# A change to a kernel

A Trainium2 kernel in raw Bass. Each change is traced through the code before it is run; then its result is given, and at the end why.

## The inputs

From the reference program:

~~~python
D_MODEL = 1024
BATCH = 1
SEQ = 1024
DEPTH = 2
GRID_W = 64
CTX_LEN = 256
HEAD_DIM = 64
BLOCK = 128
EPS = 1e-6
ROPE_BASE = 10000.0
DIFF_HEADS = 4
DIFF_V = 2 * HEAD_DIM
SWA_Q_HEADS = 8
SWA_KV_HEADS = 2
SWA_GROUP = SWA_Q_HEADS // SWA_KV_HEADS
WINDOW = 128
MLA_HEADS = 8
MLA_Q_LORA = 512
MLA_KV_LORA = 256
MLA_NOPE = 64
MLA_ROPE = 32
MLA_QK = MLA_NOPE + MLA_ROPE
MLA_V = 64
NA_HEADS = 8
NA_ROWS_MAX = 8
NA_COLS = 16
D_FF = 4 * D_MODEL
N_EVEN = (DEPTH + 1) // 2
N_ODD = DEPTH // 2
EVEN_SPLITS = (DIFF_HEADS * 2 * HEAD_DIM, DIFF_HEADS * 2 * HEAD_DIM, DIFF_HEADS * DIFF_V,
               SWA_Q_HEADS * HEAD_DIM, SWA_KV_HEADS * HEAD_DIM, SWA_KV_HEADS * HEAD_DIM)
ODD_SPLITS = (MLA_Q_LORA, MLA_KV_LORA, MLA_ROPE,
              NA_HEADS * HEAD_DIM, NA_HEADS * HEAD_DIM, NA_HEADS * HEAD_DIM)
EVEN_IN = sum(EVEN_SPLITS)
ODD_IN = sum(ODD_SPLITS)
MIX_OUT = DIFF_HEADS * DIFF_V + SWA_Q_HEADS * HEAD_DIM
kernel_name = 'hybrid_diffusion_prefix_trunk'
~~~

The reference program's inputs, by name, type and shape:

~~~text
x: float32 [1, 1024, 1024]
c: float32 [1, 1024]
ctx: float32 [1, 256, 1024]
c_ctx: float32 [1024]
ada_w: float32 [2, 1024, 6144]
ada_b: float32 [2, 6144]
norm1_g: float32 [2, 1024]
norm2_g: float32 [2, 1024]
w_out: float32 [2, 1024, 1024]
mlp_w1: float32 [2, 1024, 4096]
mlp_w2: float32 [2, 4096, 1024]
ev_w_in: float32 [1, 1024, 2304]
diff_q_g: float32 [1, 64]
diff_k_g: float32 [1, 64]
diff_lam: float32 [1, 4, 64]
diff_subln_g: float32 [1, 128]
swa_q_g: float32 [1, 64]
swa_k_g: float32 [1, 64]
swa_sink: float32 [1, 8]
od_w_in: float32 [1, 1024, 2336]
mla_qa_g: float32 [1, 512]
mla_kva_g: float32 [1, 256]
mla_wq_up: float32 [1, 512, 768]
mla_wkv_up: float32 [1, 256, 1024]
mla_q_g: float32 [1, 96]
mla_k_g: float32 [1, 96]
na_q_g: float32 [1, 64]
na_k_g: float32 [1, 64]
na_rpb: float32 [1, 8, 15, 31]
~~~

## The kernel

This version passes the check below. Parts that the changes do not touch are left out, as marked.

~~~python
from collections import namedtuple
from contextlib import ExitStack, contextmanager
import math
import numpy as np
import concourse.bass as bass
from concourse import mybir
ALU = mybir.AluOpType
ACT = mybir.ActivationFunctionType
AX = mybir.AxisListType
F32 = mybir.dt.float32
F32R = mybir.dt.float32r
P = 128
D_MODEL = 1024
KT = D_MODEL // P
SEQ = 1024
CTX = 256
TOK = SEQ + CTX
NT = TOK // P
LT = SEQ // P
GRID_W = 64
# ... lines 21 to 27 left out
NEXT_BANK = 5
SBUF_END = 229344
VECTORS, OPENING_VECTORS = 6, 2
SLICE = 4
MLA_HEADS, MLA_QK, MLA_NOPE, MLA_ROPE, MLA_V = 8, 96, 64, 32, 64
MLA_QL, MLA_KVL = 512, 256
NA_HEADS, NA_COLS, NA_ROWS = 8, 16, 8
RPB_R, RPB_C = 2 * NA_ROWS - 1, 2 * NA_COLS - 1
PADW = 2 * GRID_W - 1
def f32(ap):
    return ap.bitcast(F32)
class Phases:
    def __init__(self, nc):
        self.nc, self.before, self.kept = nc, None, []
    @contextmanager
    def phase(self, name, sems):
        st = ExitStack()
        s = namedtuple("Semaphores", sems)(*[st.enter_context(self.nc.semaphore(f"{name}_{n}")) for n in sems.split()])
# ... lines 46 to 48 left out
        self.before = (st, s)
# ... lines 50 to 53 left out
    def end(self):
        with self.nc.Block() as block:
            @block.sync
            def _(sp):
                self.clear_before(sp)
                for sem in self.kept:
                    sp.sem_clear(sem)
        self.before[0].close()
class Ahead:
    def __init__(self, k, st, name, end):
        self.k, self.name, self.end = k, name, end
        self.near, self.far, self.bias, self.tab = [st.enter_context(k.nc.semaphore(f"{name}_{n}")) for n in ("near", "far", "bias", "tab")]
        k.phases.kept += [self.near, self.far, self.bias, self.tab]
    def tile(self, name, shape, dt=F32):
# ... lines 68 to 70 left out
class RowsAhead:
    def __init__(self, k, st, name, layer, first):
        n_tok = TOK if layer == 0 else SEQ
        self.k, self.layer, self.first = k, layer, first
        self.offset = next_free(k.nc) + 8 * n_tok * (KT + FFC // P) + 3 * 8 * KT * P
        self.rows = k.nc.alloc_sbuf_tensor_at(f"{name}_rows", [P, 4, KT // 2 * P], F32, offset=self.offset)
        self.loaded = st.enter_context(k.nc.semaphore(f"{name}_loaded"))
        k.phases.kept.append(self.loaded)
# ... lines 79 to 84 stand in the diff
        self.loader, self.bias_loader, self.table, self.sink = loader, bias, table, sink
        self.mtab = self.tile("mtab", [P, 6, P])
        self.sinks = self.tile("sinks", [P, NA_HEADS]) if sink is not None else None
        self.q, self.k_ = self.tile("q", [2 * HD, 1, TOK], F32R), self.tile("k", [2 * HD, 1, TOK], F32R)
        self.q_ext, self.k_ext = self.tile("qe", [HD + 1, TOK], F32R), self.tile("ke", [HD + 1, TOK], F32R)
        if bias is not None:
            self.raw, self.rawT = self.tile("br", [P, 2 * NA_ROWS - 2, GRID_W]), self.tile("brT", [P, NA_ROWS - 1, P])
    def load(self, sp):
        if self.sink is not None:
            sp.dma_start(self.sinks[:], self.sink.unsqueeze(0).broadcast_to([P, NA_HEADS])).then_inc(self.tab, 16)
        flat = self.table.rearrange("p m c -> p (m c)") if len(self.table.shape) == 3 else self.table
        sp.dma_start(self.mtab[:].rearrange("p m c -> p (m c)")[:, 0:flat.shape[1]], flat).then_inc(self.tab, 16)
        self.loader(sp, 0, 0, (self.q[:], self.k_[:], None, self.q_ext[0:HD], self.k_ext[0:HD]), self.near, self.far)
        if self.bias_loader is not None:
            self.bias_loader(sp, 0, 0, self.raw[:], self.rawT[:], self.bias)
class DiffAhead(Ahead):
    def __init__(self, k, st, name, end):
        super().__init__(k, st, name, end)
        self.q = [self.tile(f"q{m}", [P, TOK], F32R) for m in range(2)]
        self.k0, self.v = self.tile("k0", [P, 2, TOK], F32R), self.tile("v", [P, NT, 2 * HD])
    def load(self, sp):
        k = self.k
        sp.dma_start(f32(self.q[0][:]), k.qkA[0]).then_inc(self.near, 16)
        for part in range(2):
            for half in range(2):
                sp.dma_start(f32(self.k0[half * HD:(half + 1) * HD, part]), k.qkA[8, part * HD:(part + 1) * HD]).then_inc(self.near, 16)
        sp.dma_start(f32(self.q[1][:]), k.qkA[1]).then_inc(self.far, 16)
        sp.dma_start(self.v[:], k.vA.rearrange("(t p) d -> p t d", p=P)[:, :, 0:2 * HD]).then_inc(self.far, 16)
def next_free(nc):
    return -(-nc.sbuf_base // 32) * 32
# ... lines 115 to 135 left out
    before, after = np.where(c >= q, 0, MASKED), np.where(c <= q, 0, MASKED)
# ... lines 137 to 140 left out
    first, last = np.zeros((2, P, P), np.float32)
# ... lines 142 to 146 left out
class Core:
    def __init__(self, nc, st, ins, out):
        self.nc, self.ins, self.out = nc, ins, out
        self.phases = Phases(nc)
        def sb(name, shape, dt=F32):
            return st.enter_context(nc.sbuf_tensor(name, shape, dt))
        self.xT = sb("xT", [P, KT, TOK])
        self.rstd = sb("rstd", [P, TOK])
        self.mods = sb("mods", [P, 2, 6, KT, 2])
        self.cols, self.bcols, self.sil2 = sb("cols", [P, 48]), sb("bcols", [P, 96]), sb("sil2", [P, KT, 2])
        self.ident = sb("ident_sb", [P, P])
        self.ones = sb("ones_sb", [P, P])
        self.identr = sb("identr_sb", [P, P], F32R)
        self.onesr = sb("onesr_sb", [P, P], F32R)
        self.eps = sb("eps_sb", [P, 1])
        self.ps = st.enter_context(nc.psum_tensor("ps", [P, 8, 512], F32))
        def dram(name, shape):
            return nc.dram_tensor(name, shape, F32, kind="Internal").ap()
        self.qkA = dram("qkA", [16, P, TOK])
        self.vA = dram("vA", [TOK, 512])
        self.qkB = dram("qkB", [10, P, TOK])
        self.vB = dram("vB", [TOK, P])
        self.qkC = dram("qkC", [16, 2, MLA_QK, TOK])
        self.vC = dram("vC", [TOK, 512])
        self.qkD = dram("qkD", [16, P, TOK])
        self.vD = dram("vD", [TOK, 512])
        self.hT = [dram(f"hT{i}", [NT, P, 2, KT, P]) for i in range(2)]
# ... lines 174 to 180 stand in the diff
    with k.phases.phase("open", names) as s, ExitStack() as st:
        def sb(name, shape, dt=F32):
            return st.enter_context(nc.sbuf_tensor(name, shape, dt))
        HALF = D_MODEL // 2
# ... lines 185 to 190 stand in the diff
        tmp = sb("siltmp", [P, 16])
        cols, bcols, sil2 = k.cols, k.bcols, k.sil2
        sq, acc = sb("n0_sq", [P, 2, 2, 512]), sb("n0_acc", [P, 2, TOK])
# ... lines 194 to 200 left out
        TB, CB, AB = 0, 4, 6
# ... lines 202 to 208 left out
        with nc.Block() as block:
            @block.sync
            def _(sp):
# ... lines 212 to 218 left out
                for what, n in steps:
# ... lines 220 to 223 left out
                    else:
                        if n >= WB:
# ... lines 226 to 231 stand in the diff
                pe.wait_ge(s.rows, 80)
                pe.transpose(k.ps[:, CB, 0:48], rows[:], k.ident[0:48, 0:48])
# ... lines 234 to 260 left out
                def sums(c):
                    if c == 0:
                        pe.wait_ge(s.xcpA, NT)
                        pe.wait_ge(s.xcpD, NT)
# ... lines 265 to 372 left out
def wait_then_store(sp, sem, value, begun):
    sp.wait_ge(sem, value)
    sp.sem_inc(begun, 1)
class Unit:
    def __init__(self, c0, width, heads=0, gain=None, gain_scale=1.0, rope=False, dst=None, base=0, v=0, v_dst=None,
# ... lines 378 to 384 stand in the diff
    N = len(jobs)
    first_of = [min(n for n in range(N) if jobs[n][0] == t) for t in range(NT)]
    last_of = [max(n for n in range(N) if jobs[n][0] == t) for t in range(NT)]
    head_jobs = [n for n in range(N) if units[jobs[n][1]].heads]
    value_jobs = [n for n in range(N) if units[jobs[n][1]].v]
# ... lines 390 to 393 left out
    slices = [(j, f) for j in range(U) for f in range(KT)]
    RAW, LAG, TB, GC = 6, 2, 4, 512
    MB, AB, ACCS = (3, 3, 2) if vectors and not keeps_h else (4, 7, 1)
    SUMS = 2 if keeps_h else 3
    NW, NG = len(slices), len(vectors) * D_MODEL // GC
# ... lines 399 to 411 left out
    names = ("gains scaled ropec base fmod ht h hs0 hs1 hl0 hl1 wr0 wr1 wr2 wr3 wr4 wr5 whi wlo mm sq red y root ri u w yf hi lo "
             "tr tc qd0 qd1 vc vd0 vd1 tab std rec aacc asum modd m0")
# ... lines 414 to 423 stand in the diff
        qh = sb("qh", [P, 2, 8, 2, HD], F32R)
        stage = sb("stage", [P, 2, 8, P])
        vst = sb("vst", [P, 2, v_width]) if v_width else None
        gain = {j: sb(f"gain{j}", [P, HD]) for j in hu}
        rope_at = next_free(nc)
        rope = sb("rope", [P, 2, NT, HD]) if ropes else None
        turns = {j: sb(f"turns{j}", [P, 2, NT, HD]) for j in hu if ropes}
        w_dram = w_in.rearrange("(f p) n -> f p n", p=P)
        if NG:
            free = nc.alloc_sbuf_tensor_at(f"{name}_aacc", [P, 2, GC], F32, offset=rope_at)
            a_acc = [free[:], k.rstd[:, 0:2 * GC].rearrange("p (w n) -> p w n", w=2)][0:ACCS]
            a_dram = k.ins["ada_w"][layer].rearrange("(k p) (g n) -> g k p n", p=P, n=GC)
            a_group = [j * D_MODEL // GC + y for j in vectors for y in range(D_MODEL // GC)]
        assert ahead_of is None or nc.sbuf_base <= ahead_of.end
# ... lines 438 to 443 stand in the diff
            @block.sync
            def _(sp):
                def fetch_h(t):
                    if t >= 2:
                        sp.wait_ge(s.mm, last_of[t - 2] + 1)
                    sp.dma_start(h_tile(t), h_dram[t]).then_inc(hl[t % 2], 16)
                def store_h(t):
                    sp.wait_ge(s.h, t + 1)
                    sp.dma_start(h_dram[t], h_tile(t)).then_inc(hs[t % 2], 16)
# ... lines 453 to 457 left out
                def store_v(n):
                    t, u, x = jobs[n][0], units[jobs[n][1]], nth_value[n]
                    sp.wait_ge(s.vc, x + 1)
                    sp.dma_start(u.v_dst[t * P:(t + 1) * P], vst[:, x % 2, 0:u.v]).then_inc(vd[x % 2], 16)
                def fetch_vectors(a):
                    x = NW + a
                    if a < RAW:
                        sp.wait_ge(s.wlo, x - RAW + 1)
# ... lines 466 to 481 stand in the diff
                            sp.dma_start(rope[:], k.ins["rope64"]).then_inc(s.ropec, 16)
                    if x == KT and not keeps_h:
                        fetch_h(1)
                for n, (t, j) in enumerate(jobs):
                    if keeps_h and n == first_of[t]:
                        store_h(t)
                    if not keeps_h and n == last_of[t] and t + 2 < NT:
                        fetch_h(t + 2)
                    for m in turned_after(n):
                        store_heads(m)
                    if ahead_of is not None and n == N // 2:
# ... lines 493 to 498 stand in the diff
                    for a in slices_at(n - 1) if n else ():
                        if a + RAW < NG * KT:
                            fetch_vectors(a + RAW)
                for m in rest:
                    store_heads(m)
                for p in range(2):
# ... lines 505 to 507 left out
                    if keeps_h:
                        sp.wait_ge(hs[p], 16 * NT // 2)
            @block.tensor
            def _(pe):
                def products(n):
                    t, j = jobs[n]
                    u = units[j]
                    if n == first_of[t]:
# ... lines 516 to 522 stand in the diff
                        if n - MB in nth_value:
                            pe.wait_ge(s.vc, nth_value[n - MB] + 1)
                    c = slice(u.c0, u.c0 + u.width)
                    o = k.ps[:, n % MB, 0:u.width]
                    for f in range(KT):
                        if t == 0:
                            pe.wait_ge(s.wlo, j * KT + f + 1)
# ... lines 530 to 542 left out
                def vector_sums(g):
                    pe.wait_ge(s.aacc, 2 * (g + 1) * KT)
# ... lines 545 to 563 left out
            def _(act):
                def modulate(t, tiles):
# ... lines 566 to 568 left out
                    for f in tiles:
                        a = nc.scalar.activation(h[:, f], h[:, f], ACT.Identity, scale=k.mods[:, layer, 1, f, w:w + 1],
                                                 bias=k.mods[:, layer, 0, f, w:w + 1])
                    if tiles[-1] == KT - 1:
                        a.then_inc(s.fmod, 1)
                        act.wait_ge(s.fmod, t + 1)
                        if t >= 2:
# ... lines 576 to 585 stand in the diff
                    act.wait_ge(s.mm, n + 1)
                    if x:
                        act.wait_ge(s.red, x)
# ... lines 589 to 609 left out
                    nc.scalar.copy(stage[:, x % 2, 0:u.heads],
                                   k.ps[:, TB + 2 * (x % 2):TB + 2 * (x % 2) + 2].rearrange("p b (g q) -> p (b g) q", q=P)[:, 0:u.heads]).then_inc(s.tc, 1)
                if sums_at is not None:
# ... lines 613 to 621 stand in the diff
                    if t == 0 and j + 1 < U:
                        cut(j + 1)
                    if units[j].v:
                        values(n)
                    if units[j].heads:
# ... lines 627 to 638 left out
            def _(dve):
                def split_h(t):
                    dve.wait_ge(s.ht, t + 1)
                    nc.vector.tensor_tensor(hb[:, t % 2, 1], h[:], f32(hb[:, t % 2, 0]), ALU.subtract).then_inc(s.h, 1)
                def cut(j):
                    for f in range(KT):
                        x, u = j * KT + f, units[j]
                        c = slice(u.c0, u.c0 + u.width)
                        dve.wait_ge(s.whi, x + 1)
                        nc.vector.tensor_tensor(wl[:, f, c], raw[:, x % RAW, 0:u.width], f32(wh[:, f, c]), ALU.subtract).then_inc(s.wlo, 1)
# ... lines 649 to 683 left out
                def inverse(t):
                    if sums_at is not None and t < NT:
                        q = slice(t * P, (t + 1) * P)
                        dve.wait_ge(s.std, t * P // 512 + 1)
# ... lines 688 to 694 stand in the diff
                        dve.wait_ge(s.asum, g - ACCS + 1)
                    for w in range(2):
                        here = a_acc[g % ACCS][:, w]
                        if f == 0:
                            part = nc.vector.tensor_scalar(here, raw[:, x % RAW], k.sil2[:, f, w:w + 1], None, ALU.mult)
# ... lines 700 to 702 left out
                        part.then_inc(s.aacc, 1)
# ... lines 704 to 721 left out
                for n, (t, j) in enumerate(jobs):
                    if t == 0 and j + 1 < U:
                        cut(j + 1)
                    if n == 0:
                        if ropes:
                            dve.wait_ge(s.tab, 3 * len(hu))
                        else:
                            dve.wait_ge(s.gains, 16 * len(hu))
                            scaled = 0
                            for g in hu:
                                if units[g].gain_scale != 1.0:
                                    nc.vector.tensor_scalar(gain[g][:], gain[g][:], units[g].gain_scale, None, ALU.mult).then_inc(s.scaled, 1)
# ... lines 734 to 754 left out
            def _(pool):
# ... lines 756 to 763 left out
                def turning_tables(j, scaled):
                    if units[j].gain_scale != 1.0:
                        nc.gpsimd.tensor_scalar(gain[j][:], gain[j][:], units[j].gain_scale, None, ALU.mult).then_inc(s.scaled, 1)
# ... lines 767 to 784 left out
                if keeps_h:
                    for t in range(1, NT):
                        base(t)
class Rank:
    def __init__(self, col0, rank, extra, rank_gain, w_up, heads_gain, gain_scale, base, values):
# ... lines 790 to 796 stand in the diff
    jobs = [(t, r) for t in range(NT) for r in (0, 1) if r or t < LT]
    N = len(jobs)
    last_of = [max(n for n in range(N) if jobs[n][0] == t) for t in range(NT)]
    first_of = [min(n for n in range(N) if jobs[n][0] == t) for t in range(NT)]
# ... lines 801 to 804 left out
    slices = ([(0, f, False) for f in range(KT)] + [(1, f, False) for f in range(KT)]
              + [(0, f, True) for f in range(RT[0])] + [(1, f, True) for f in range(RT[1])])
    nth_slice = {x: n for n, x in enumerate(slices)}
    RAW, LAG = 3, 2
    IB, LB, UB, TB = (0, 7), 1, 3, 5
    names = ("gains scaled ropec hl0 hl1 wr0 wr1 wr2 whi wlo mm sql rl rli low ah alo at atc up kr kq kb ka ku kc rk kx vc "
             "sqd red y root ri yn w u yf hi lo tr tc qd0 qd1 qd2 qd3 vd")
# ... lines 812 to 823 stand in the diff
        lowT = sb("lowT", [P, 2, MLA_QL // P, P], F32R)
        kr, kturn, ksq = sb("kr", [P, 2, R]), sb("kturn", [P, 3, R]), sb("ksq", [P, R])
# ... lines 826 to 834 left out
        rope = k.rstd[:, 0:2 * NT * R].rearrange("p (c t r) -> p c t r", c=2, t=NT)
        w_dram = w_in.rearrange("(f p) n -> f p n", p=P)
        u_dram = [x.w_up.rearrange("(f p) n -> f p n", p=P) for x in ranks]
# ... lines 838 to 843 stand in the diff
            @block.sync
            def _(sp):
                def fetch_h(t):
                    if t >= 2:
                        sp.wait_ge(s.mm, last_of[t - 2] + 1)
# ... lines 849 to 856 stand in the diff
                    t, r = jobs[n]
                    for b in range(4):
                        sp.wait_ge(s.tc, batch(n, b))
                        dst = k.qkC[ranks[r].base + 2 * b:ranks[r].base + 2 * b + 2].rearrange("h a r q -> r (h a) q")
                        sp.dma_start(dst[:, :, t * P:(t + 1) * P], stage[:, b]).then_inc(qd[b], 16)
                def store_v(n):
# ... lines 863 to 872 stand in the diff
                        sp.dma_start(rope, k.ins["rope32"]).then_inc(s.ropec, 16)
                        k.phases.clear_before(sp)
                    if x == KT:
                        fetch_h(1)
# ... lines 877 to 888 left out
            @block.tensor
            def _(pe):
# ... lines 891 to 897 stand in the diff
                            pe.wait_ge(s.kr, nth_value[n - 2] + 1)
                    o = k.ps[:, IB[n % 2], 0:ranks[r].width]
                    for f in range(KT):
                        if t == 0:
                            pe.wait_ge(s.wlo, nth_slice[r, f, False] + 1)
# ... lines 903 to 915 left out
                def up_products(n):
# ... lines 917 to 922 left out
                    if t == 0:
                        pe.wait_ge(s.wlo, nth_slice[r, RT[r] - 1, True] + 1)
# ... lines 925 to 952 left out
                        up_products(n)
            @block.scalar
# ... lines 955 to 961 stand in the diff
                    x = ranks[jobs[n][1]]
                    act.wait_ge(s.mm, n + 1)
# ... lines 964 to 1042 left out
            def _(dve):
                def cut(x):
                    r, f, up = slices[x]
                    dve.wait_ge(s.whi, x + 1)
                    hi, lo = (uh[r][:, f], ul[r][:, f]) if up else (wh[r][:, f], wl[r][:, f])
                    nc.vector.tensor_tensor(lo, raw[:, x % RAW, 0:ranks[r].up if up else ranks[r].width], f32(hi),
                                            ALU.subtract).then_inc(s.wlo, 1)
# ... lines 1050 to 1066 left out
                def heads(n):
# ... lines 1068 to 1070 left out
                    src = (ups.rearrange("p (h d) -> p h d", d=MLA_NOPE + MLA_V)[:, :, 0:w] if values
# ... lines 1072 to 1077 left out
                    nc.vector.tensor_tensor(y[:, :, 0:w], src, rs[:].unsqueeze(2).broadcast_to([P, H, w]), ALU.mult).then_inc(s.y, 1)
# ... lines 1079 to 1138 left out
class BiasSpread:
    NAMES = "zero rows rowsR wide wideR turned bias"
    HR = NA_HEADS * RPB_R
    def __init__(self, k, rpb):
        self.k, self.rpb = k, rpb
# ... lines 1144 to 1177 left out
class Piece:
    def __init__(self, q, runs, masks=(), bias=None):
        self.q, self.masks, self.bias = q, masks, bias
        self.tiles, self.mm, col = [], [], 0
        for key, n in runs:
            for c in range(0, n, P):
                self.tiles.append(((key + c) // P, min(P, n - c)))
            while n:
                m = min(n, 512 - col % 512)
                if self.mm and self.mm[-1][0] + self.mm[-1][2] == col and self.mm[-1][1] + self.mm[-1][2] == key and col % 512:
                    self.mm[-1] = (self.mm[-1][0], self.mm[-1][1], self.mm[-1][2] + m)
                else:
                    self.mm.append((col, key, m))
                col, key, n = col + m, key + m, n - m
        self.width = col
# ... lines 1193 to 1214 left out
class Step:
    def __init__(self, block, key, q, n, first, last):
        self.block, self.key, self.q, self.n, self.first, self.last = block, key, q, n, first, last
# ... lines 1218 to 1229 left out
def attend(k, name, pieces, heads, load_head, parts, split, v_width, mix, mix_col, sink=None, bias=None, beside=None, ahead=None, ahead_of=None, rows_of=None):
# ... lines 1231 to 1236 left out
    V, NU, BLOCKS = 2 * NS, 2 * NQ, 2 * NB
    three = parts == "three"
    PT, LAG = 4, 3 if split else 2
# ... lines 1240 to 1243 left out
    EB, OB, TB = 5, 6, 7
# ... lines 1245 to 1247 left out
    place = [V] * NU
# ... lines 1249 to 1251 left out
        place[u] = min(first_step[b] - 3, following - max(1, NS // NQ))
# ... lines 1253 to 1267 left out
    with k.phases.phase(name, names) as s, ExitStack() as st:
        def sb(nm, shape, dt=F32):
            return st.enter_context(nc.sbuf_tensor(f"{name}_{nm}", shape, dt))
# ... lines 1271 to 1294 left out
        if bias is not None:
            BR, ND = 2 * NA_ROWS - 2, NA_ROWS - 1
            raw = [ahead.raw, sb("br", [P, BR, GRID_W])]
# ... lines 1298 to 1309 left out
        def near_loaded(eng, i, p):
            if p or ahead is None:
                eng.wait_ge(s.ld0 if p == 0 else s.ld1, i * 16 * near + 16 * near)
            elif isinstance(i, int) and i == 0:
                eng.wait_ge(ahead.near, 16 * near)
            else:
                eng.wait_ge(s.ld0, i * 16 * near)
        def far_loaded(eng, i, p):
            if p or ahead is None:
                eng.wait_ge(s.lf0 if p == 0 else s.lf1, i * 16 * far + 16 * far)
            elif isinstance(i, int) and i == 0:
                eng.wait_ge(ahead.far, 16 * (far - 1))
                eng.wait_ge(s.lf0, 16)
            else:
                eng.wait_ge(s.lf0, i * 16 * far + 16)
        def bias_loaded(eng, i, p):
            if p:
                eng.wait_ge(s.bl1, i * 6 * 16 + 6 * 16)
# ... lines 1328 to 1660 left out
def stacked_loader(qk, q_base, k_index, v_dram, v_index, v_width, n_q):
    def load(sp, i, p, places, near, far):
        if sp is None:
            return 3, 3
        q_sb, k_sb, v_sb, q_top, k_top = places
        h, kh, vh = i * 2 + p, k_index(i, p), v_index(i, p)
        if q_sb is not None:
            keys(sp, h, kh, q_sb, k_sb, q_top, k_top, near, far)
        if v_sb is not None:
            sp.dma_start(v_sb, v_dram.rearrange("(t p) d -> p t d", p=P)[:, :, bass.ds(vh * v_width, v_width)]).then_inc(far, 16)
# ... lines 1671 to 1678 left out
def parts_loader(k):
    def load(sp, i, p, places, near, far):
        if sp is None:
            return 2, 3
        q_sb, k_sb, v_sb, _, _ = places
        h = i * 2 + p
        one = lambda x: k.qkC[bass.ds(x, 1)].squeeze(0)
        for part, sem in enumerate((near, far)):
            sp.dma_start(f32(q_sb[0:MLA_QK, part, 0:SEQ]), one(h)[part, :, 0:SEQ]).then_inc(sem, 16)
            sp.dma_start(f32(k_sb[0:MLA_QK, part]), one(h + MLA_HEADS)[part]).then_inc(sem, 16)
        sp.dma_start(v_sb, k.vC.rearrange("(t p) d -> p t d", p=P)[:, :, bass.ds(h * MLA_V, MLA_V)]).then_inc(far, 16)
    return load
def bias_loader(k):
    def load(sp, i, p, place, placeT, sem):
        first_row = (i * 2 + p) * RPB_R + 1
        for q in range(2):
            sp.dma_start(place[q * GRID_W:(q + 1) * GRID_W],
                         k.bias[:, bass.ds(first_row - q, 2 * NA_ROWS - 2)]).then_inc(sem, 16)
            for key in range(2):
                first = 1 + q - key
                rows = k.biasT[:, first:first + 2 * NA_ROWS - 2].rearrange("k (d two) h c -> k d two h c", two=2)[:, :, 0]
                sp.dma_start(placeT[key * GRID_W:(key + 1) * GRID_W, :, q * GRID_W:(q + 1) * GRID_W],
                             rows[:, :, bass.ds(i * 2 + p, 1)].squeeze(2)).then_inc(sem, 16)
    return load
def attend_diff(k, name, ins, ahead, rows_of):
    nc = k.nc
    pieces = [Piece(q, [(0, TOK)]) for q in range(LT)] + [Piece(q, [(SEQ, CTX)]) for q in range(LT, NT)]
    NQ, V, PAIRS, DV = NT, 2 * NT, DIFF_HEADS // 2, 2 * HD
    names = "ld0 ld1 lm0 lm1 lf0 lf1 lam lp lr le l1 nl S mx ex r1 c mix T ev pv r0 o st0 st1"
    with k.phases.phase(name, names) as s, ExitStack() as st:
        def sb(nm, shape, dt=F32):
            return st.enter_context(nc.sbuf_tensor(f"{name}_{nm}", shape, dt))
# ... lines 1711 to 1720 left out
        TB, OB = 6, 7
# ... lines 1722 to 1732 left out
        N = PAIRS * V
# ... lines 1734 to 1923 left out
def add_gated(k, dve, layer, gate, n, bank, n_tok):
    for w, a, b in ((0, 0, SEQ), (1, SEQ, n_tok)):
        if b > a:
            x = k.xT[:, bass.ds(n, 1), a:b].squeeze(1)
            ps = k.ps[:, bank:bank + (n_tok + 511) // 512].rearrange("p b c -> p (b c)")[:, a:b]
            ins = k.nc.vector.scalar_tensor_tensor(out=x, in0=ps, scalar=k.mods[:, layer, gate, bass.ds(n, 1), w], in1=x,
                                                   op0=ALU.mult, op1=ALU.add)
    return ins
def layer_end(k, name, layer, n_tok, parts, w_out, w1, w2, ahead, subln=None, following=None):
# ... lines 1933 to 1936 left out
    C, F, U = FF // FFC, FFC // P, FFC // P + KT
    NP, NU = len(parts), len(parts) * KT
# ... lines 1939 to 1962 left out
    with k.phases.phase(name, names) as s, ExitStack() as st:
        def sb(nm, shape, dt=F32):
            return st.enter_context(nc.sbuf_tensor(f"{name}_{nm}", shape, dt))
        hh, hl = sb("hh", [P, KT, n_tok], F32R), sb("hl", [P, KT, n_tok], F32R)
# ... lines 1967 to 1971 left out
        raw = sb("raw", [P, 2, KT, P])
# ... lines 1973 to 1991 left out
        w_dram = w_out.rearrange("(f p) (n c) -> n p f c", p=P, c=P)
# ... lines 1993 to 1998 left out
        def places(e):
# ... lines 2000 to 2006 left out
        with nc.Block() as block:
            @block.sync
            def _(sp):
# ... lines 2010 to 2034 left out
                def chunk(c, first, last):
                    for e in range(U):
# ... lines 2037 to 2040 left out
                        src = w1_dram[bass.ds(c, 1), e].squeeze(0) if e < F else w2_dram[bass.ds(c, 1), e - F].squeeze(0)
# ... lines 2042 to 2057 left out
            def _(pe):
# ... lines 2059 to 2132 left out
                def modulation_sums(c, first):
                    pe.wait_ge(s.aacc, 2 * (c * KT + KT))
# ... lines 2135 to 2197 left out
            def _(act):
# ... lines 2199 to 2205 left out
                def high_rows(t):
                    fs = slice(halves(t)[0], halves(t)[-1] + 1)
                    act.wait_ge(s.T, t + 1)
                    nc.scalar.copy(hh[:, fs, t * P:(t + 1) * P], turned(t)[:, fs]).then_inc(s.hi, 1)
                def high_early(t):
                    fs = slice(early_f[0], early_f[-1] + 1)
                    act.wait_ge(s.TE, t + 1)
                    nc.scalar.copy(hh[:, fs, t * P:(t + 1) * P], turned(t)[:, fs]).then_inc(s.hiE, 1)
                def cut_out(u):
# ... lines 2215 to 2217 left out
                    nc.scalar.copy(w1h[:, u % 2], raw[:, u % 2]).then_inc(s.whi, 1)
# ... lines 2219 to 2229 left out
                def modulate(p, f):
# ... lines 2231 to 2233 left out
                    nc.scalar.activation(here, here, ACT.Identity, scale=k.mods[:, layer, 4, f, m:m + 1],
                                         bias=k.mods[:, layer, 3, f, m:m + 1]).then_inc(s.fm, 1)
                    act.wait_ge(s.fm, p * KT + f + 1)
                    nc.scalar.copy(hh[:, f, c0:c0 + w], here).then_inc(s.hh, 1)
                def cut(c, e, first):
                    wh, _, nf = places(e)
                    act.wait_ge(s.wr0 if e % 2 == 0 else s.wr1, 8 * NU + c * (8 * U) + (e // 2 + 1) * 16)
                    if first and e < 2:
                        act.wait_ge(s.mm, NU - 1 + e)
                    elif waits_for(e) >= 0 or not first:
                        act.wait_ge(s.mm, nth(c, waits_for(e)))
                    nc.scalar.copy(wh[:, e % 2], raw[:, e % 2, 0:nf]).then_inc(s.whi, 1)
# ... lines 2246 to 2312 left out
            def _(dve):
# ... lines 2314 to 2330 left out
                def low_rows(t):
                    dve.wait_ge(s.hi, t + 1)
                    fs, q = slice(halves(t)[0], halves(t)[-1] + 1), slice(t * P, (t + 1) * P)
                    nc.vector.tensor_tensor(hl[:, fs, q], turned(t)[:, fs], f32(hh[:, fs, q]), ALU.subtract).then_inc(s.lo, 1)
                def low_early(t):
                    dve.wait_ge(s.hiE, t + 1)
                    fs, q = slice(early_f[0], early_f[-1] + 1), slice(t * P, (t + 1) * P)
                    nc.vector.tensor_tensor(hl[:, fs, q], turned(t)[:, fs], f32(hh[:, fs, q]), ALU.subtract).then_inc(s.loE, 1)
                def cut_out(u):
                    dve.wait_ge(s.whi, u + 1)
                    nc.vector.tensor_tensor(w1l[:, u % 2], raw[:, u % 2], f32(w1h[:, u % 2]), ALU.subtract).then_inc(s.wlo, 1)
# ... lines 2342 to 2361 left out
                def split(p, f):
# ... lines 2363 to 2365 left out
                    nc.vector.tensor_tensor(hl[:, f, at], here, f32(hh[:, f, at]), ALU.subtract).then_inc(s.h, 1)
                def cut(c, e):
                    wh, wl, nf = places(e)
                    dve.wait_ge(s.whi, nth(c, e))
                    nc.vector.tensor_tensor(wl[:, e % 2], raw[:, e % 2, 0:nf], f32(wh[:, e % 2]), ALU.subtract).then_inc(s.wlo, 1)
# ... lines 2371 to 2412 left out
                def chunk(c, first, last):
                    for e in range(U):
# ... lines 2415 to 2428 left out
                        else:
                            dve.wait_ge(s.mm, nth(c, e))
                            add_gated(k, dve, layer, 5, e - F, SB * (e % 2), n_tok).then_inc(s.x, 1)
# ... lines 2432 to 2444 left out
                def modulation_part(c, f, first):
                    dve.wait_ge(s.aw, 16 * (c * KT + f + 1))
                    if f:
                        dve.wait_ge(s.aacc, 2 * (c * KT + f))
# ... lines 2449 to 2452 left out
                    for w in range(2):
# ... lines 2454 to 2458 left out
                        part.then_inc(s.aacc, 1)
# ... lines 2460 to 2482 left out
def trunk(nc, out, **ins):
    with ExitStack() as st:
        k = Core(nc, st, ins, out)
        ev = ins["ev_w_in"][0]
        load_b = stacked_loader(k.qkB, 0, lambda i, p: 8 + i // 2, k.vB, lambda i, p: i // 2, HD, TOK)
        load_d = stacked_loader(k.qkD, 0, lambda i, p: i * 2 + p + 8, k.vD, lambda i, p: i * 2 + p, HD, SEQ)
        ahead_b = HeadAhead(k, st, "hb", SBUF_END, load_b, ins["wtab"], sink=ins["swa_sink"][0])
# ... lines 2490 to 2503 stand in the diff
               ahead=ahead_b, ahead_of=ahead_a)
        attend_diff(k, "aa", ins, ahead_a, rows_0)
        layer_end(k, "e0", 0, TOK, [(0, 512), (512, 512), (1024, 256)], ins["w_out"][0], ins["mlp_w1"][0], ins["mlp_w2"][0], rows_0,
                  subln=ins["diff_subln_g"][0], following=ins["ada_w"][1])
        od = ins["od_w_in"][0]
# ... lines 2509 to 2519 stand in the diff
               "two", True, HD, k.mix[1], 512, bias=bias_loader(k), ahead=ahead_d, rows_of=rows_1)
        layer_end(k, "e1", 1, SEQ, [(0, 512), (512, 512)], ins["w_out"][1], ins["mlp_w1"][1], ins["mlp_w2"][1], rows_1)
        k.phases.end()
# ... lines 2523 to 2538 left out
~~~

## The check

Each version is built for the chip and then run in the instruction-level simulator with its race detector on. The run must end, and the outputs must be finite and agree with the reference within bounds. A version can fail by a data race, a semaphore race, a deadlock, NaN or inf, wrong values, a read of memory that it has not written, or a refusal by the build. The simulator fills memory that was never written with NaN and refuses most reads of bytes that still belong to an earlier tile.

## Change 1, to the kernel above

~~~diff
--- before.py
+++ after.py
@@ -79,6 +79,21 @@
     def load(self, sp):
         rows = self.k.mix[self.layer].rearrange("(t p) d -> p t d", p=P)
         sp.dma_start(self.rows[:], rows[:, 0:4, self.first * P:(self.first + KT // 2) * P]).then_inc(self.loaded, 16)
+class WeightsAhead:
+    def __init__(self, k, st, name, layer, slices, place, with_h=True):
+        self.k, self.layer, self.slices, self.with_h = k, layer, slices, with_h
+        raw = k.nc.alloc_sbuf_tensor_at(f"{name}_raw", [P, 3072], F32, offset=next_free(k.nc))
+        self.h = k.nc.alloc_sbuf_tensor_at(f"{name}_h", [P, 2 * KT * P], F32, offset=next_free(k.nc) + 12288) if with_h else None
+        self.places = [raw[:, x * place:x * place + src.shape[1]] for x, src in enumerate(slices)]
+        self.loaded = st.enter_context(k.nc.semaphore(f"{name}_loaded"))
+        k.phases.kept.append(self.loaded)
+    def load(self, sp):
+        if self.with_h:
+            sp.dma_start(self.h[:], self.k.hT[self.layer][0].rearrange("p a f q -> p (a f q)")).then_inc(self.loaded, 16)
+        for place, src in zip(self.places, self.slices):
+            sp.dma_start(place, src).then_inc(self.loaded, 16)
+    def wait(self, eng):
+        eng.wait_ge(self.loaded, 16 * (len(self.slices) + self.with_h))
 class HeadAhead(Ahead):
     def __init__(self, k, st, name, end, loader, table, sink=None, bias=None):
         super().__init__(k, st, name, end)
@@ -174,7 +189,7 @@
         self.mix = [dram(f"mix{i}", [TOK, D_MODEL]) for i in range(2)]
         self.bias = dram("rpb_bias", [GRID_W, NA_HEADS * RPB_R, GRID_W])
         self.biasT = dram("rpb_biasT", [GRID_W, RPB_R + 1, NA_HEADS, GRID_W])
-def opening(k):
+def opening(k, next_weights):
     nc, i = k.nc, k.ins
     names = ("consts rows rowsT cols ones neg e1 inv silu sh xin0 xin1 xin2 xin3 xTd xcpA xcpD "
              "aw0 aw1 aw2 ada rowcp colT modd m0 sq acc sum root")
@@ -185,6 +200,7 @@
         HF = HALF // P
         N_HALVES = OPENING_VECTORS * D_MODEL // HALF
         XB, WB = 4, 3
+        sb("ahead", [P, 3072])
         rows = sb("rows", [48, P])
         brows = sb("brows", [96, P])
         sil = sb("sil", [P, 16])
@@ -226,6 +242,7 @@
                             sp.wait_ge(s.ada, n - WB + 1)
                         c = (n % 2) * HALF
                         sp.dma_start(aw[:, n % WB], ada_w[n // 2, :, :, c:c + HALF]).then_inc(aw_sem[n % WB], 16)
+                next_weights.load(sp)
             @block.tensor
             def _(pe):
                 pe.wait_ge(s.consts, 16)
@@ -378,7 +395,7 @@
                  latents=False):
         self.c0, self.width, self.heads, self.gain, self.gain_scale = c0, width, heads, gain, gain_scale
         self.rope, self.dst, self.base, self.v, self.v_dst, self.latents = rope, dst, base, v, v_dst, latents
-def project(k, name, layer, w_in, col0, n_cols, units, keeps_h, sums_at=None, vectors=(), ahead_of=None):
+def project(k, name, layer, w_in, col0, n_cols, units, keeps_h, sums_at=None, vectors=(), ahead_of=None, begun=None, next_weights=None):
     nc = k.nc
     U = len(units)
     jobs = [(t, j) for t in range(NT) for j in range(U) if t < LT or not units[j].latents]
@@ -414,10 +431,10 @@
     with k.phases.phase(name, names) as s, ExitStack() as st:
         def sb(nm, shape, dt=F32):
             return st.enter_context(nc.sbuf_tensor(f"{name}_{nm}", shape, dt))
+        raw = sb("wraw", [P, RAW, 512])
+        hb = sb("hb", [P, 2, 2, KT, P], F32R)
         wh, wl = sb("wh", [P, KT, n_cols], F32R), sb("wl", [P, KT, n_cols], F32R)
-        raw = sb("wraw", [P, RAW, 512])
         h = sb("hfull", [P, KT, P]) if keeps_h else None
-        hb = sb("hb", [P, 2, 2, KT, P], F32R)
         sq, y = sb("sqh", [P, 512]), sb("yh", [P, 2, 512])
         w_, u_ = (sb("w_", [P, 512]), sb("u_", [P, 512])) if ropes else (None, None)
         rs = sb("rsh", [P, 8])
@@ -438,6 +455,20 @@
         h_dram = k.hT[layer].rearrange("t p a f q -> t p (a f q)")
         wr = (s.wr0, s.wr1, s.wr2, s.wr3, s.wr4, s.wr5)
         hs, hl, qd, vd = (s.hs0, s.hs1), (s.hl0, s.hl1), (s.qd0, s.qd1), (s.vd0, s.vd1)
+        def raw_loaded(eng, x):
+            if begun is None:
+                eng.wait_ge(wr[x % RAW], 16 * (x // RAW + 1))
+            elif x < RAW:
+                begun.wait(eng)
+            else:
+                eng.wait_ge(wr[x % RAW], 16 * (x // RAW))
+        def h_loaded(eng, t):
+            if begun is None or t % 2:
+                eng.wait_ge(hl[t % 2], 16 * (t // 2 + 1))
+            elif t == 0:
+                begun.wait(eng)
+            else:
+                eng.wait_ge(hl[0], 16 * (t // 2))
         def h_tile(t):
             return f32(hb[:, t % 2].rearrange("p a f q -> p (a f q)"))
         with nc.Block() as block:
@@ -466,16 +497,17 @@
                     else:
                         sp.wait_ge(s.aacc, 2 * (a - RAW + 1))
                     sp.dma_start(raw[:, x % RAW], a_dram[a_group[a // KT], a % KT]).then_inc(wr[x % RAW], 16)
-                if not keeps_h:
+                if not keeps_h and begun is None:
                     fetch_h(0)
                 for x, (j, f) in enumerate(slices):
                     if x >= RAW:
                         sp.wait_ge(s.wlo, x - RAW + 1)
                     u = units[j]
-                    sp.dma_start(raw[:, x % RAW, 0:u.width], w_dram[f, :, col0 + u.c0:col0 + u.c0 + u.width]).then_inc(wr[x % RAW], 16)
+                    if x >= RAW or begun is None:
+                        sp.dma_start(raw[:, x % RAW, 0:u.width], w_dram[f, :, col0 + u.c0:col0 + u.c0 + u.width]).then_inc(wr[x % RAW], 16)
                     if x == RAW - 1:
                         k.phases.clear_before(sp)
-                    if x == 3:
+                    if x == (3 if begun is None else RAW):
                         for j in hu:
                             sp.dma_start(gain[j][:], units[j].gain.unsqueeze(0).broadcast_to([P, HD])).then_inc(s.gains, 16)
                         if ropes:
@@ -493,6 +525,13 @@
                         ahead_of.load(sp)
                     if units[j].v:
                         store_v(n)
+                    if next_weights is not None and n == first_of[NT - 1] + 1:
+                        sp.wait_ge(s.wlo, NW)
+                        if NG:
+                            sp.wait_ge(s.aacc, 2 * NG * KT)
+                        sp.wait_ge(s.mm, last_of[NT - 2] + 1)
+                        sp.wait_ge(hs[0], 16 * NT // 2)
+                        next_weights.load(sp)
                     if n == U - 1:
                         for a in range(min(RAW, NG * KT)):
                             fetch_vectors(a)
@@ -516,7 +555,7 @@
                         if keeps_h:
                             pe.wait_ge(s.h, t + 1)
                         else:
-                            pe.wait_ge(hl[t % 2], 16 * (t // 2 + 1))
+                            h_loaded(pe, t)
                     if n >= MB:
                         if n - MB in nth_head:
                             pe.wait_ge(s.y, nth_head[n - MB] + 1)
@@ -576,10 +615,10 @@
                             act.wait_ge(s.mm, last_of[t - 2] + 1)
                             act.wait_ge(hs[t % 2], 16 * (t // 2))
                         nc.scalar.copy(hb[:, t % 2, 0], h[:]).then_inc(s.ht, 1)
-                def cut(j):
-                    for f in range(KT):
+                def cut(j, fs=range(KT)):
+                    for f in fs:
                         x, u = j * KT + f, units[j]
-                        act.wait_ge(wr[x % RAW], 16 * (x // RAW + 1))
+                        raw_loaded(act, x)
                         nc.scalar.copy(wh[:, f, u.c0:u.c0 + u.width], raw[:, x % RAW, 0:u.width]).then_inc(s.whi, 1)
                 def squares(n):
                     u, x = units[jobs[n][1]], nth_head[n]
@@ -613,9 +652,11 @@
                     for c, (c0, n) in enumerate(token_chunks(TOK)):
                         nc.scalar.activation(k.rstd[:, c0:c0 + n], k.ps[:, sums_at + c, 0:n], ACT.Sqrt, bias=k.eps[:],
                                              scale=1.0 / D_MODEL).then_inc(s.std, 1)
+                first = range(3 if keeps_h and begun is not None else 0)
+                cut(0, first)
                 if keeps_h:
                     modulate(0, range(KT))
-                cut(0)
+                cut(0, range(len(first), KT))
                 if keeps_h:
                     modulate(1, range(KT // 2))
                 for n, (t, j) in enumerate(jobs):
@@ -688,7 +729,7 @@
                         nc.vector.reciprocal(k.rstd[:, q], k.rstd[:, q]).then_inc(s.rec, 1)
                 def vector_part(a):
                     x, g, f = NW + a, a // KT, a % KT
-                    dve.wait_ge(wr[x % RAW], 16 * (x // RAW + 1))
+                    raw_loaded(dve, x)
                     if f:
                         dve.wait_ge(s.aacc, 2 * a)
                     elif g >= ACCS:
@@ -790,7 +831,7 @@
         self.rank, self.extra, self.col0, self.rank_gain, self.w_up = rank, extra, col0, rank_gain, w_up
         self.heads_gain, self.gain_scale, self.base, self.values = heads_gain, gain_scale, base, values
         self.width, self.up = rank + extra, w_up.shape[1]
-def project_low_rank(k, name, layer, w_in, q, kv):
+def project_low_rank(k, name, layer, w_in, q, kv, begun):
     nc = k.nc
     H, D, R = MLA_HEADS, MLA_QK, MLA_ROPE
     ranks = (q, kv)
@@ -812,12 +853,12 @@
     with k.phases.phase(name, names) as s, ExitStack() as st:
         def sb(nm, shape, dt=F32):
             return st.enter_context(nc.sbuf_tensor(f"{name}_{nm}", shape, dt))
+        raw = sb("raw", [P, RAW, 1024])
+        hb = sb("hb", [P, 2, 2, KT, P], F32R)
         wh = [sb(f"wh{r}", [P, KT, x.width], F32R) for r, x in enumerate(ranks)]
         wl = [sb(f"wl{r}", [P, KT, x.width], F32R) for r, x in enumerate(ranks)]
         uh = [sb(f"uh{r}", [P, RT[r], x.up], F32R) for r, x in enumerate(ranks)]
         ul = [sb(f"ul{r}", [P, RT[r], x.up], F32R) for r, x in enumerate(ranks)]
-        raw = sb("raw", [P, RAW, 1024])
-        hb = sb("hb", [P, 2, 2, KT, P], F32R)
         lsum, lr = sb("lsum", [P, 1]), sb("lr", [P, 1])
         low = sb("low", [P, MLA_QL])
         lowc = sb("lowc", [P, 2, MLA_QL], F32R)
@@ -838,6 +879,16 @@
         h_dram = k.hT[layer].rearrange("t p a f q -> t p (a f q)")
         ups = k.ps[:, UB:UB + 2].rearrange("p b c -> p (b c)")
         wr, hl, qd = (s.wr0, s.wr1, s.wr2), (s.hl0, s.hl1), (s.qd0, s.qd1, s.qd2, s.qd3)
+        def raw_loaded(eng, x):
+            if x < RAW:
+                begun.wait(eng)
+            else:
+                eng.wait_ge(wr[x % RAW], 16 * (x // RAW))
+        def h_loaded(eng, t):
+            if t == 0:
+                begun.wait(eng)
+            else:
+                eng.wait_ge(hl[t % 2], 16 * ((t + 1) // 2))
         def batch(n, b):
             return n * 4 + b + 1
         with nc.Block() as block:
@@ -849,8 +900,7 @@
                     sp.dma_start(f32(hb[:, t % 2].rearrange("p a f q -> p (a f q)")), h_dram[t]).then_inc(hl[t % 2], 16)
                 def fetch_w(x):
                     r, f, up = slices[x]
-                    if x >= RAW:
-                        sp.wait_ge(s.wlo, x - RAW + 1)
+                    sp.wait_ge(s.wlo, x - RAW + 1)
                     src = u_dram[r][f] if up else w_dram[f, :, ranks[r].col0:ranks[r].col0 + ranks[r].width]
                     sp.dma_start(raw[:, x % RAW, 0:ranks[r].up if up else ranks[r].width], src).then_inc(wr[x % RAW], 16)
                 def store(n):
@@ -863,10 +913,10 @@
                     t, x = jobs[n][0], nth_value[n]
                     sp.wait_ge(s.vc, x + 1)
                     sp.dma_start(k.vC[t * P:(t + 1) * P], vst[:]).then_inc(s.vd, 16)
-                fetch_h(0)
                 for x in range(len(slices)):
-                    fetch_w(x)
-                    if x == 2:
+                    if x >= RAW:
+                        fetch_w(x)
+                    if x == RAW:
                         for r in range(2):
                             sp.dma_start(rgain[r], ranks[r].rank_gain.unsqueeze(0).broadcast_to([P, ranks[r].rank])).then_inc(s.gains, 16)
                             sp.dma_start(gain[r], ranks[r].heads_gain.unsqueeze(0).broadcast_to([P, D])).then_inc(s.gains, 16)
@@ -891,7 +941,7 @@
                 def products(n):
                     t, r = jobs[n]
                     if n == first_of[t]:
-                        pe.wait_ge(hl[t % 2], 16 * (t // 2 + 1))
+                        h_loaded(pe, t)
                     if n >= 2:
                         pe.wait_ge(s.low, n - 1)
                         if n - 2 in nth_value:
@@ -955,7 +1005,7 @@
             def _(act):
                 def cut(x):
                     r, f, up = slices[x]
-                    act.wait_ge(wr[x % RAW], 16 * (x // RAW + 1))
+                    raw_loaded(act, x)
                     dst = uh[r][:, f] if up else wh[r][:, f]
                     nc.scalar.copy(dst, raw[:, x % RAW, 0:ranks[r].up if up else ranks[r].width]).then_inc(s.whi, 1)
                 def low_rank(n):
@@ -2490,14 +2540,18 @@
         ahead_a = DiffAhead(k, st, "ha", ahead_b.end)
         rows_0, rows_1 = RowsAhead(k, st, "h0", 0, KT // 2), RowsAhead(k, st, "h1", 1, 0)
         ahead_d = HeadAhead(k, st, "hd", SBUF_END, load_d, ins["ntab"], bias=bias_loader(k))
-        opening(k)
+        rows_of = lambda w, f: w[f * P:(f + 1) * P]
+        weights_a = WeightsAhead(k, st, "wa", 0, [rows_of(ev, f)[:, 0:512] for f in range(6)], 512)
+        weights_c = WeightsAhead(k, st, "wc", 1, [rows_of(ins["od_w_in"][0], f)[:, 0:MLA_QL] for f in range(3)], 1024)
+        weights_b = WeightsAhead(k, st, "wb", 0, [rows_of(ev, f)[:, 1536:2048] for f in range(6)], 512, with_h=False)
+        opening(k, weights_b)
         project(k, "pb", 0, ev, 1024, 1280, [
             Unit(512, 512, 8, ins["swa_q_g"][0], HD ** -0.5, True, k.qkB, 0),
             Unit(1024, 256, 2, ins["swa_k_g"][0], 1.0, True, k.qkB, 8, v=128, v_dst=k.vB),
-            Unit(0, 512, v=512, v_dst=k.vA)], keeps_h=True, vectors=(2, 3))
+            Unit(0, 512, v=512, v_dst=k.vA)], keeps_h=True, vectors=(2, 3), begun=weights_b, next_weights=weights_a)
         project(k, "pa", 0, ev, 0, 1024, [
             Unit(0, 512, 8, ins["diff_q_g"][0], HD ** -0.5, True, k.qkA, 0),
-            Unit(512, 512, 8, ins["diff_k_g"][0], 1.0, True, k.qkA, 8)], keeps_h=False, ahead_of=ahead_b, vectors=(4, 5))
+            Unit(512, 512, 8, ins["diff_k_g"][0], 1.0, True, k.qkA, 8)], keeps_h=False, ahead_of=ahead_b, vectors=(4, 5), begun=weights_a)
         attend(k, "ab", window_pieces(), 8,
                load_b,
                "two", False, HD, k.mix[0], 512, sink=ins["swa_sink"][0], beside=BiasSpread(k, ins["na_rpb"][0]),
@@ -2509,11 +2563,11 @@
         project(k, "pd", 1, od, MLA_QL + MLA_KVL + MLA_ROPE, 1536, [
             Unit(0, 512, 8, ins["na_q_g"][0], HD ** -0.5, False, k.qkD, 0, latents=True),
             Unit(512, 512, 8, ins["na_k_g"][0], 1.0, False, k.qkD, 8),
-            Unit(1024, 512, v=512, v_dst=k.vD)], keeps_h=True, sums_at=NEXT_BANK)
+            Unit(1024, 512, v=512, v_dst=k.vD)], keeps_h=True, sums_at=NEXT_BANK, next_weights=weights_c)
         project_low_rank(k, "pc", 1, od,
             Rank(0, MLA_QL, 0, ins["mla_qa_g"][0], ins["mla_wq_up"][0], ins["mla_q_g"][0], MLA_QK ** -0.5, 0, False),
             Rank(MLA_QL, MLA_KVL, MLA_ROPE, ins["mla_kva_g"][0], ins["mla_wkv_up"][0], ins["mla_k_g"][0], 1.0,
-                 MLA_HEADS, True))
+                 MLA_HEADS, True), weights_c)
         attend(k, "ac", [Piece(q, [(0, TOK)]) for q in range(LT)], MLA_HEADS, parts_loader(k), "three", True, MLA_V, k.mix[1], 0, ahead_of=ahead_d)
         attend(k, "ad", neighbour_pieces(), NA_HEADS,
                load_d,
~~~

### Trace

1. Hunks in order.
 - `WeightsAhead`: aliases `[P,3072]` at `next_free`, an `h` of 2048 floats 12288 bytes on, and a kept `loaded` semaphore.
 - `opening`: new parameter, `sb("ahead",[P,3072])`, and a load after its last fetches.
 - `project`: `raw` and `hb` allocated first; `raw_loaded`/`h_loaded`; `fetch_h(0)` and six weight fetches skipped; gains moved to x=6; a load near the end; `cut` split.
 - `project_low_rank`: same placement, three fetches and `fetch_h(0)` skipped, gains and `clear_before` moved from x=2 to x=3.
 - `trunk`: three objects, passed on.

2. Do the aliases cover the right bytes? `next_free` is taken while only Core's tensors are allocated, and `alloc_sbuf_tensor_at` is given its offset. Every phase enters with that same base, so `raw` is first. In `project` it is 6*512*4 = 12288 bytes per partition, in `project_low_rank` 3*1024*4 = 12288. `hb` follows at +12288, and `hb[:,0]` is 2*8*128 = 2048 floats, the size of `h`. `next_free` rounds up to 32; the existing `rope_at = next_free(nc)` just before `rope = sb(...)` uses the same convention. The places step by 512 or 1024, matching `raw[:, x % RAW]`.

3. Are the columns right? For pb, slices 0..5 are unit 0, c0=512 with col0=1024, so 1536:2048, f=0..5; `weights_b` has exactly these. For pa, 0+0:512. For pc, slices 0..2 are rank 0, columns 0:512, f=0..2. The `h` source is `hT[layer][0]`, laid out `(a f q)` as `h_dram[0]` is. All agree.

4. Counts on `loaded`: `weights_b` 6 DMAs, wait 96; `weights_a` 7, wait 112; `weights_c` 4, wait 64. Each waits for the full total of all increments, so no partial sum can be mistaken. Per the Trainium skill's DMA page, only the full count means that all data has landed; these waits ask for that.

5. Counts on `wr`. With `begun`, slot 0's first own DMA is x=6, waited as 16*(6//6)=16. x=11 waits 16, x=12 waits 32. Vector slices in pb start at x=24: slot 0 has had x=6,12,18,24, four DMAs, and waits 16*4=64. In pa x=16 uses slot 4: x=10 and 16, waits 32. In pc x=3 waits 16, x=6 waits 32. Closed.

6. Counts on `hl`. pa: t=0 waits `loaded`, t=1 waits hl1≥16, t=2 hl0≥16, t=8 hl0≥64 after fetches 2,4,6,8. pc: t=1 gives 16*(2//2)=16, t=2 16*(3//2)=16, t=9 80, t=8 64. All match the DMAs issued.

7. Is the early load in pb safe against live data? NT=10, three units per tile, so it falls at n=28. It waits `s.wlo` ≥ 24, which follows both the ScalarE and VectorE reads of every weight slice. `s.aacc` ≥ 2*4*8 = 64 covers the vector slices, since `part.then_inc` stands inside the loop over w. `s.mm` ≥ `last_of[8]+1` = 27 frees `hb[0]` of tile 8 from the PE. `hs[0]` ≥ 80 covers five even stores, which all read `hb[0]`, the first of them writing `hT[0][0]`. The VectorE read in `split_h(8)` increments `s.h`, which the PE waits on before tile 8. Tile 9 lives in `hb[1]`. Nothing still uses the target.

8. Can that wait deadlock SP? SP sits at n=28 before `fetch_vectors` for `slices_at(27)`. If an unissued vector slice is needed for aacc 64, SP waits for itself. `slices_at` is left out. Only slices a<26 trigger a further fetch (a+6<32); those must lie in jobs up to 26. Spread evenly, 32 parts over some 27 jobs leave about 3 or 4 after job 26, a≥28, which trigger none. The printed lines do not close it entirely. In the other direction, `store_v(28)` has already run, and value x=19 needs the store of x=17 (n=26), issued. Stage slots for head x=18 and 19 need stores of x=16 and 17 (n=24, 25), which `turned_after` should have given by n=28.

9. pd: tile 9 has units 1 and 2 only because unit 0 is `latents`; `first_of[9]+1` = N-1 exists. NG=0, so no aacc wait. `s.wlo` ≥ 24, `hs[0]` ≥ 80 are reachable: all slice fetches and even-tile stores precede it in SP's stream. `raw` and `hb` there are at the same offsets as pc's.

10. Gains moved behind a wait in `project`: at x=6 SP first waits `s.wlo` ≥ 1. Does `wlo` depend on gains? ScalarE does `cut(0, range(3))` at once on `loaded`, then `modulate(0)`, then f=3..7. VectorE's wait on `s.tab` or `s.gains` stands at `n == 0`, after `cut(j + 1)` and inside the job loop. For pb, Pool's `base(t)` for t≥1 comes last, so tile 0's base must come earlier; its lines are left out. With the first cuts done before modulate, VectorE can only be held by tile 0's split, which no gain feeds in the printed lines.

11. Same in pc: gains and rope now come after `fetch_w(3)`, which waits `wlo` ≥ 1. If VectorE or ScalarE awaited gains before cutting slice 0, the kernel would hang. Those lines are left out; for slice 0 the printed `cut` on both engines names only `loaded` and `whi`. `clear_before` one trip later touches only the earlier phase's semaphores, and both phases' sets are already allocated together.

12. The split `cut`: `range(len(first), KT)` gives 3..7 for pb, and 0..7 with an empty first part for pa and pd. `whi` still counts x in order, so VectorE's `whi` ≥ x+1 holds.

13. Overwrites after consumption: pa's x=6 fetch waits `wlo` ≥ 1, which follows `begun.wait` for all seven DMAs. `fetch_h(2)` waits `mm` ≥ `last_of[0]+1`, after the PE waited `loaded`. pc is alike. In opening, `ahead` reserves the bytes, so no opening tile shares them. Opening's growth is 12288 bytes; its full sum cannot be formed, yet the visible large tensors leave wide room. Three more kept semaphores, cleared in `end` with the others.

14. Weighing. Addresses, columns and every semaphore count agree. The riskiest new access is the load into `raw` and `hb[0]` while pb and pd still run, closed by the four waits before `next_weights.load(sp)`. What remains is a possible hang through the left-out `slices_at` or an early gains wait in pc, neither indicated by printed lines. The forecast is a pass.

Verdict before the run: it passes the check (chance of passing: 80 in 100).

### Result

The version read memory that it had not written, or went out of bounds.

~~~text
RuntimeError: Attempt to read data for sbuf tensor pb_wraw (id: 51) accessed memory that's potentially conflicting with
  - wb_raw_72 (line 85, 
~~~

## Trying a fix

The message, cut after "line 85", says that a read through `pb_wraw` met bytes belonging to `wb_raw`. `opening` fills them through `wb_raw`; in `pb`, `cut(0, first)` waits for `loaded`, but then copies `raw[:, x % RAW, 0:u.width]`, where `raw` is the new tensor `pb_wraw`. No write through `pb_wraw` has claimed slots 0 to 5. The address and wait agree, the tensor does not; the skipped first fetches set this off. `pa_wraw`, `pc_raw` and tile 0 of both `hb` tensors repeat it. A repair must read through the tensor that the early load wrote. Binding `raw` and `hb` once to full-shaped tensors of `WeightsAhead` also covers left-out uses, likely including the matmul operands; the `sb` calls remain to reserve the space.

~~~diff
--- before.py
+++ after.py
@@ -83,12 +83,13 @@
     def __init__(self, k, st, name, layer, slices, place, with_h=True):
         self.k, self.layer, self.slices, self.with_h = k, layer, slices, with_h
-        raw = k.nc.alloc_sbuf_tensor_at(f"{name}_raw", [P, 3072], F32, offset=next_free(k.nc))
-        self.h = k.nc.alloc_sbuf_tensor_at(f"{name}_h", [P, 2 * KT * P], F32, offset=next_free(k.nc) + 12288) if with_h else None
-        self.places = [raw[:, x * place:x * place + src.shape[1]] for x, src in enumerate(slices)]
+        self.raw = k.nc.alloc_sbuf_tensor_at(f"{name}_raw", [P, 3072 // place, place], F32, offset=next_free(k.nc))
+        self.hb = k.nc.alloc_sbuf_tensor_at(f"{name}_hb", [P, 2, 2, KT, P], F32R, offset=next_free(k.nc) + 12288) if with_h else None
+        self.places = [self.raw[:, x, 0:src.shape[1]] for x, src in enumerate(slices)]
         self.loaded = st.enter_context(k.nc.semaphore(f"{name}_loaded"))
         k.phases.kept.append(self.loaded)
     def load(self, sp):
         if self.with_h:
-            sp.dma_start(self.h[:], self.k.hT[self.layer][0].rearrange("p a f q -> p (a f q)")).then_inc(self.loaded, 16)
+            sp.dma_start(f32(self.hb[:, 0].rearrange("p a f q -> p (a f q)")),
+                         self.k.hT[self.layer][0].rearrange("p a f q -> p (a f q)")).then_inc(self.loaded, 16)
         for place, src in zip(self.places, self.slices):
             sp.dma_start(place, src).then_inc(self.loaded, 16)
@@ -434,4 +435,8 @@
         raw = sb("wraw", [P, RAW, 512])
         hb = sb("hb", [P, 2, 2, KT, P], F32R)
+        if begun is not None:
+            raw = begun.raw
+            if begun.with_h:
+                hb = begun.hb
         wh, wl = sb("wh", [P, KT, n_cols], F32R), sb("wl", [P, KT, n_cols], F32R)
         h = sb("hfull", [P, KT, P]) if keeps_h else None
@@ -854,6 +859,7 @@
         def sb(nm, shape, dt=F32):
             return st.enter_context(nc.sbuf_tensor(f"{name}_{nm}", shape, dt))
-        raw = sb("raw", [P, RAW, 1024])
-        hb = sb("hb", [P, 2, 2, KT, P], F32R)
+        sb("raw", [P, RAW, 1024])
+        sb("hb", [P, 2, 2, KT, P], F32R)
+        raw, hb = begun.raw, begun.hb
         wh = [sb(f"wh{r}", [P, KT, x.width], F32R) for r, x in enumerate(ranks)]
         wl = [sb(f"wl{r}", [P, KT, x.width], F32R) for r, x in enumerate(ranks)]
~~~

The early load and all its readers now name one tensor, in `pb`, `pa` and `pc`. The shapes equal the reserved ones: 12288 bytes for `raw`, 16384 for `hb`, so the space total is unchanged. The load still writes only `hb[:, 0]`, leaving tile 9 in `hb[:, 1]`. Remaining risks are ownership kept more coarsely than by bytes, and a hang in left-out lines that this refusal hid. The existing early tiles make the naming cure likely. Chance of passing: 80 in 100.

The patched version passed the check.

The run confirms that this refusal is gone and that none hid behind it; the patched version was not run on a chip. The patch only quiets the check: addresses, transfers and waits stay as in the failing version, and only the tensor handles change, in name and shape and, for `hb`, in declared dtype. It gives up nothing of the change: all three early loads remain. The parts for `hb` and for `pc` were not tested alone. That the matmul operands are covered was a guess at left-out lines.

## Why change 1 failed

The deciding rule is in the check's statement: most reads are refused when their bytes still belong to another tensor, and this copy's was. A wait orders the read after the load, but does not change whose bytes they are.

Before the change, `project` and `project_low_rank` fetched each slice into `raw` by their own DMA, and in `pa` and `pc` `fetch_h(0)` filled `hb[:, 0]`, so writer and reader were one tensor.

On a chip only addresses count. The code places both tensors at the same base, and the wait asks for every increment of 16, so the copy would likely read the right data. The repair then satisfies the checker rather than curing a data fault; no chip run shows it.

The trace in hindsight. Step 2 asked "Do the aliases cover the right bytes?" and closed on equal offsets, sizes and strides. It assumed that equal bytes make the data readable under a second name, although the check says that it "refuses most reads of bytes that still belong to an earlier tile".

The printed kernel showed the needed form: `raw = [ahead.raw, sb("br", [P, BR, GRID_W])]` keeps the handle that the early load wrote. Step 2's convention from `rope_at` concerned placement only; there `free` is used as `a_acc` under its own name.

Steps 13 and 14 repeated the gap: the ordering of `raw` and `hb[0]` was tested, ownership was not. Step 14's "What remains is a possible hang" was therefore false: the refusal of the read remained too. The counts in steps 4 to 6 hold. The possible hangs left open in steps 8 and 11 rest on lines that the patched version keeps, and it ran to the end in the simulator.

To carry over. When a prefetch moves a load into an alias tensor at a fixed offset, check that each read of the loaded bytes, until they are written through another tensor, goes through the tensor that the load wrote; matching addresses and full semaphore waits do not satisfy this checker.
